# A change to a kernel

A Trainium2 kernel in raw Bass. Each change is traced through the code before it is run; then its result is given, and at the end why.

## The inputs

From the reference program:

~~~python
D_MODEL = 1024
BATCH = 1
SEQ = 256
DEPTH = 1
DEC_BATCH = 1
DEC_SEQ = 1024
PAST_LEN = 256
GRID_W = 64
D_ATT = 512
N_HEADS_ATT = 8
HEAD_DIM = 64
WIN_H = 8
WIN_W = 16
BAND_W = 2 * WIN_W
ATT_QBLOCK = 128
ATT_SCALE = HEAD_DIM ** -0.5
NEG_INF = -1e30
D_RG = 512
N_RG_BLOCKS = 8
RG_BLOCK = D_RG // N_RG_BLOCKS
CONV_W = 4
CONV_PAD_L = 2
CONV_PAD_R = 1
RG_C = 8.0
D_IN = 3 * D_ATT + 2 * D_RG
D_MIX = D_ATT + D_RG
N_KEYS = 128
N_EXPERTS = N_KEYS * N_KEYS
PEER_HEADS = 8
PEER_D_KEY = 256
PEER_D_HALF = PEER_D_KEY // 2
PEER_TOPK = 16
PEER_CHUNK = 128
RMS_EPS = 1e-6
kernel_name = "hybrid_natten_rglru_peer_diffusion_step"
_drawn_inputs = setup_inputs
def setup_inputs(seed: int = 0) -> dict:
    key = jax.random.key(seed)
    ks = jax.random.split(key, 26)
    nrm = lambda k, shape, s: jax.random.normal(k, shape, jnp.float32) * s
    lam_u = jax.random.uniform(ks[18], (DEPTH, 2, D_RG), jnp.float32, minval=0.9, maxval=0.999)
    return {
        "x_prompt": nrm(ks[0], (BATCH, SEQ, D_MODEL), 1.0),
        "x_sample": nrm(ks[1], (DEC_BATCH, DEC_SEQ, D_MODEL), 1.0),
        "c": nrm(ks[2], (DEC_BATCH, D_MODEL), 1.0),
        "cache_k": nrm(ks[3], (DEC_BATCH, DEPTH, PAST_LEN, N_HEADS_ATT, HEAD_DIM), 1.0),
        "cache_v": nrm(ks[4], (DEC_BATCH, DEPTH, PAST_LEN, N_HEADS_ATT, HEAD_DIM), 1.0),
        "state_rglru": nrm(ks[5], (DEC_BATCH, DEPTH, 2, D_RG), 0.5),
        "c_ctx": nrm(ks[6], (D_MODEL,), 1.0),
        "w_mod": nrm(ks[7], (DEPTH, D_MODEL, 6 * D_MODEL), 0.5 * D_MODEL ** -0.5),
        "b_mod": nrm(ks[8], (DEPTH, 6 * D_MODEL), 0.02),
        "norm_mix_w": 1.0 + nrm(ks[9], (DEPTH, D_MODEL), 0.02),
        "w_in": nrm(ks[10], (DEPTH, D_MODEL, D_IN), D_MODEL ** -0.5),
        "rpb": nrm(ks[11], (DEPTH, N_HEADS_ATT, 2 * WIN_H - 1, 2 * WIN_W - 1), 0.1),
        "conv_w": nrm(ks[12], (DEPTH, CONV_W, D_RG), CONV_W ** -0.5),
        "conv_b": nrm(ks[13], (DEPTH, D_RG), 0.02),
        "rg_w_a": nrm(ks[14], (DEPTH, 2, N_RG_BLOCKS, RG_BLOCK, RG_BLOCK), RG_BLOCK ** -0.5),
        "rg_b_a": nrm(ks[15], (DEPTH, 2, D_RG), 0.02),
        "rg_w_i": nrm(ks[16], (DEPTH, 2, N_RG_BLOCKS, RG_BLOCK, RG_BLOCK), RG_BLOCK ** -0.5),
        "rg_b_i": nrm(ks[17], (DEPTH, 2, D_RG), 0.02),
        "rg_lambda": jnp.log(lam_u) - jnp.log1p(-lam_u),
        "w_out": nrm(ks[19], (DEPTH, D_MIX, D_MODEL), D_MIX ** -0.5),
        "norm_ffn_w": 1.0 + nrm(ks[20], (DEPTH, D_MODEL), 0.02),
        "peer_w_q": nrm(ks[21], (DEPTH, D_MODEL, PEER_HEADS * PEER_D_KEY), D_MODEL ** -0.5),
        "peer_sub_keys": nrm(ks[22], (DEPTH, 2, N_KEYS, PEER_D_HALF), PEER_D_HALF ** -0.5),
        "peer_u": nrm(ks[23], (DEPTH, N_EXPERTS, D_MODEL), D_MODEL ** -0.5),
        "peer_v": nrm(ks[24], (DEPTH, N_EXPERTS, D_MODEL), 0.5),
        "norm_f_w": 1.0 + nrm(ks[25], (D_MODEL,), 0.02),
    }
def setup_inputs(seed=0):
    import zlib
    import numpy as np
    out = dict(_drawn_inputs(seed))
    spreads = {}
    factors = {'cache_k': 3.426,
     'cache_v': 2.861,
     'state_rglru': 6.07,
     'norm_mix_w': 2.859,
     'rpb': 8.0,
     'rg_b_a': 8.0,
     'rg_b_i': 6.837,
     'norm_ffn_w': 4.646,
     'norm_f_w': 2.803}
    for name, (base, spread) in spreads.items():
        noise = np.random.default_rng([zlib.crc32(name.encode()), seed]).standard_normal(out[name].shape)
        drawn = base * np.exp(spread * noise) if base else spread * noise
        out[name] = __import__('jax').numpy.asarray(drawn.astype(out[name].dtype))
    for name, factor in factors.items():
        out[name] = (out[name] * factor).astype(out[name].dtype)
    return out
~~~

## The kernel

This version passes the check below. Parts that the changes do not touch are left out, as marked.

~~~python
import itertools
from contextlib import ExitStack
from dataclasses import dataclass
import numpy as np
import concourse.bass as bass
from concourse import mybir
FP32 = mybir.dt.float32
FP32R = mybir.dt.float32r
BF16 = mybir.dt.bfloat16
U32 = mybir.dt.uint32
I32 = mybir.dt.int32
ALU = mybir.AluOpType
# ... lines 13 to 15 left out
D = 1024
KD = D // P
# ... lines 18 to 21 left out
DENSE_TILES = 4
GATHER_TILES = TILES - DENSE_TILES
CONTEXT_GATHER = 2
PLACE_DOTS = 32
# ... lines 26 to 34 left out
N_KEYS = 128
PEER_HEADS = 8
TOPK = 16
SLOTS = PEER_HEADS * TOPK
# ... lines 39 to 59 left out
        self.engine, self.semaphore, self.n = engine, semaphore, 0
# ... lines 61 to 82 left out
    def sem(self, name):
        semaphore = self.stack.enter_context(self.nc.semaphore(f"{self.stage}_{name}"))
        self.semaphores.append(semaphore)
        return semaphore
# ... lines 87 to 91 left out
        for semaphore in self.semaphores:
# ... lines 93 to 277 left out
        last = nc.tensor.matmul(row_ps[g * MOD_ROWS:(g + 1) * MOD_ROWS, :], keep["silu"][:, k, :], slab(k),
                                start=(k < 4), stop=(k >= 4), tile_position=(0, g * MOD_ROWS))
# ... lines 280 to 295 left out
KEY_RING = 4
# ... lines 297 to 300 left out
class Ahead:
    def __init__(self, keep, signals):
        self.row_in = [signals.sem(f"ahead_in{n}") for n in range(KEY_RING)]
        self.dots = signals.sem("ahead_dots")
# ... lines 305 to 309 left out
class Edge:
    def __init__(self, scope, signals):
        self.u_raw = scope.sb("u_raw", [P, 2, KD, P])
        self.u_id = scope.sb("u_id", [P, 2, KEYS_PER_ROUND], I32)
        self.dot = scope.sb("dot", [P, 2, KEYS_PER_ROUND])
        self.act_row = scope.sb("act_row", [P, SLOTS])
        self.h2_in = signals.sem("edge_h2_in")
        self.late_row = [self.u_raw[:, n, :, :].rearrange("p k n -> p (k n)") for n in range(LATE_RING - 4)]
        self.late_in = [signals.sem(f"edge_late_in{n}") for n in range(LATE_RING)]
# ... lines 319 to 324 stand in the diff
    if n >= KEY_RING:
        pool.wait_ge(ahead.dots, n - KEY_RING + 1)
    nc.gpsimd.indirect_dma_start(
        out=ahead.row[:, n % KEY_RING, :], out_offset=None, in_=io["u_rows"],
        in_offset=bass.IndirectOffsetOnAxis(ap=ahead.keep["expert_id"].cut(n, n + 1), axis=0))\
      .then_inc(ahead.row_in[n % KEY_RING], 16)
def key_dot(nc, ahead, dve, n):
    row = ahead.row[:, n % KEY_RING, :]
    dve.wait_ge(ahead.row_in[n % KEY_RING], 16 * (n // KEY_RING) + 16)
    nc.vector.tensor_tensor_reduce(out=row, in0=row, in1=ahead.x[:, n // SLOTS - ahead.first, :], scale=1.0, scalar=0.0,
                                   op0=ALU.mult, op1=ALU.add, accum_out=ahead.keep["dot"][:, n:n + 1])\
      .then_inc(ahead.dots, 1)
VALUE_GROUPS = 3
LATE_GROUPS = 14
class Values:
    GROUPS = P // 4
    def __init__(self, scope, signals, out, last_row):
# ... lines 342 to 348 left out
        self.row_in = [signals.sem(f"val_row_in{n}") for n in range(VALUE_GROUPS)]
        self.zeroed = signals.sem("val_zeroed")
        self.factor_ready = signals.sem("val_factor_ready")
        self.turned = signals.sem("val_turned")
        self.spread_ready = signals.sem("val_spread_ready")
        self.done = signals.sem("val_done")
        self.out_ready = signals.sem("val_out_ready")
        self.stored = signals.sem("val_stored")
# ... lines 357 to 365 left out
def factor_spread(nc, val, act, k, ps):
    act.wait_ge(val.turned, k + 1)
    act.wait_ge(val.zeroed, 1)
# ... lines 369 to 398 left out
def values_store(val, sp, k, target):
    sp.wait_ge(val.out_ready, k + 1)
    sp.dma_start(target.rearrange("p (k n) -> p k n", k=4), val.out).then_inc(val.stored, 16)
# ... lines 402 to 407 left out
class Early:
    def __init__(self, signals, name, k_ctx=None, first_bank=None):
# ... lines 410 to 412 left out
        self.slab_in = [[signals.sem(f"{name}_slab_in{b}{n}") for n in range(2)] for b in range(self.count)]
        self.k_in = signals.sem(f"{name}_k_in")
# ... lines 415 to 428 left out
def projection_and_rg_lru(nc, io, keep, g, hT, fused, v, early, ahead=None, units=(), spare=None, front=None):
    w_mod = io["w_mod"].rearrange("(j p) n -> p j n", p=P)
    context = g is CTX
    NT, TILES_G, CH = g.tokens, g.tiles, g.chunks
    C = len(CH)
# ... lines 434 to 438 left out
    RING = 2 * C
    with Scope(nc, f"proj_{g.name}") as s:
# ... lines 441 to 539 left out
        def _(pe):
# ... lines 541 to 588 left out
            for slot in range(SLOTS_PER_SLAB):
                gate_products(RG_TILES - 1, slot)
                for u in v_units(slot):
# ... lines 592 to 596 left out
                    else:
                        pe.wait_ge(v_taken, u - RING + 1)
# ... lines 599 to 683 left out
        def _(dve):
# ... lines 685 to 687 left out
            z, acc, z2, tmp = [work[:, n, :, :] for n in range(4)]
# ... lines 689 to 707 left out
            def dots(count):
# ... lines 709 to 735 left out
            def tile(ct, is_last):
# ... lines 737 to 759 left out
                if context:
                    edge = (NT - 1, 0)
# ... lines 762 to 783 left out
def attention(nc, io, keep, g, fused, v, catT, early, ahead=None, units=()):
# ... lines 785 to 798 left out
    with Scope(nc, f"att_{g.name}") as s:
# ... lines 800 to 816 left out
        v_in = s.sem("v_in")
        bias_in = [s.sem(f"bias_in{n}") for n in range(PAIRS)]
        bias_ready = s.sem("bias_ready")
        zeroed = s.sem("zeroed")
# ... lines 821 to 825 left out
        o_made = s.sem("o_made")
# ... lines 827 to 836 left out
        if not context:
            @block.sync
            def _(sp):
                for q in range(PAIRS):
# ... lines 841 to 843 left out
                    if q == 0:
                        sp.dma_start(v_ctx[:, :, :], io["v_ctx"].rearrange("l p n -> p l n")).then_inc(v_in, 16)
# ... lines 846 to 863 left out
        def _(pe):
# ... lines 865 to 889 left out
            def weigh(i):
                n, j = STEPS[i]
                _, key0, _, width, _ = QUERIES[n]
                pe.wait_ge(probT_ready, 2 * i + 2)
                if i:
                    pe.wait_ge(placed, i)
                chunks = parts(width)
                for c, (at, w) in enumerate(chunks):
                    for half in range(2):
                        cut = slice((2 * j + half) * HD, (2 * j + half + 1) * HD)
                        if at < width:
                            values = v[0:w, at // P + key0 // P, cut]
                        else:
                            values = v[:, at // P, cut] if context else v_ctx[:, (at - width) // P, cut]
                        last = nc.tensor.matmul(o_ps[64 * half:64 * half + 64, 0:P], values,
                                                probT[0:w, (2 * i + half) % TURNED, c, :],
                                                start=(c == 0), stop=(c == len(chunks) - 1))
                last.then_inc(o_made, 1)
# ... lines 908 to 921 left out
            for i in range(len(STEPS)):
# ... lines 923 to 928 left out
                if i == 1 and not context:
                    pe.wait_ge(v_in, 16)
# ... lines 931 to 935 left out
        def _(act):
# ... lines 937 to 943 left out
            def move(i, half):
                n, j = STEPS[i]
                h, width = 2 * i + half, QUERIES[n][3]
                keys = parts(width)
                act.wait_ge(prob_turned, h + 1)
                if i >= 2:
                    act.wait_ge(o_made, i - 1)
# ... lines 951 to 972 left out
        def _(dve):
            nc.vector.memset(zeros[:, :], 0.0).then_inc(zeroed, 1)
# ... lines 975 to 977 left out
            def dots(i):
                for _ in range(DOTS * (i + 1) // len(STEPS) - DOTS * i // len(STEPS)):
                    key_dot(nc, ahead, dve, dots_left.pop(0))
            def lowest(i):
# ... lines 982 to 985 left out
                if i == 0:
                    dve.wait_ge(zeroed, 1)
                for half in range(2):
# ... lines 989 to 992 left out
                    target = low_ctx if width else low
# ... lines 994 to 1024 left out
            def place(i):
                n, j = STEPS[i]
                at = g.at + QUERIES[n][0] * P
                dve.wait_ge(o_made, i + 1)
# ... lines 1029 to 1040 left out
def out_projection(nc, io, keep, g, catT, scratch, ahead=None, units=(), queries=None):
# ... lines 1042 to 1044 left out
    with Scope(nc, f"out_{g.name}") as s:
# ... lines 1046 to 1084 left out
        def _(sp):
# ... lines 1086 to 1095 left out
            sp.dma_start(scratch["gate"][:, cnd, :], gate[1][:, :]).then_inc(gate_out, 16)
            if queries:
                queries.load(io, sp)
            for i in range(PAIRS):
                for j in range(2):
                    sp.wait_ge(x1_ready, 2 * i + j + 1)
                    sp.dma_start(scratch["x1"][g.first + 2 * i + j], x1[:, j, :]).then_inc(x1_out[j], 16)
                if i + 1 < PAIRS:
                    load_x(i + 1)
                if not context and 2 * i + 2 == DENSE_TILES + 2:
                    sp.wait_ge(h2_ready, DENSE_TILES)
                    sp.dma_start(scratch["h2T"], catT[:, :, 0:DENSE_TILES * P]).then_inc(h2_out, 16)
# ... lines 1108 to 1152 left out
        def _(act):
# ... lines 1154 to 1174 left out
            if queries:
                made = keep["dot"][:, 0:CONTEXT_GATHER * SLOTS]
                act.wait_ge(ahead.dots, CONTEXT_GATHER * SLOTS)
                nc.scalar.activation(made, made, ACT.Gelu).then_inc(queries.gelu_ready, 1)
        @block.vector
        def _(dve):
            nc.vector.memset(eps[:, :], EPS).then_inc(eps_ready, 1)
            dots_left = list(units)
            def dots(count):
# ... lines 1184 to 1235 left out
class Queries:
    def __init__(self, scope, signals):
# ... lines 1238 to 1240 left out
        self.slab_in = [signals.sem(f"queries_slab_in{n}") for n in range(2)]
        self.keys_in = signals.sem("queries_keys_in")
        self.gelu_ready = signals.sem("queries_gelu_ready")
# ... lines 1244 to 1252 left out
        last = nc.tensor.matmul(q_ps[:, 0:width], slab[:, k, ct * P:(ct + 1) * P], h2T[:, k, at:at + width],
                                start=(k == 0), stop=(k == KD - 1))
# ... lines 1255 to 1257 left out
def routing(nc, io, keep, g, h2T, scratch, routes, ahead=None, val=None, early=None, queries=None, front=None):
# ... lines 1259 to 1261 left out
    C = len(CH)
# ... lines 1263 to 1274 left out
    with Scope(nc, f"route_{g.name}") as s:
# ... lines 1276 to 1325 left out
        def _(sp):
# ... lines 1327 to 1342 left out
            if not context:
                for i in range(NG):
                    sp.wait_ge(h2_ready, i + 1)
                    sp.dma_start(scratch["h2"][i], h2[:, i % 2, :]).then_inc(h2_out[i % 2], 16)
# ... lines 1347 to 1476 left out
        def _(dve):
# ... lines 1478 to 1589 left out
            if val:
                nc.vector.memset(val.spread[:, :], 0.0).then_inc(val.zeroed, 1)
# ... lines 1592 to 1632 left out
def place_weights(nc, io, keep, scratch, routes, ahead, edge):
    first, second, weight = routes
    UNITS = PEER_HEADS // 2 * LATENT_TILES
    BATCH, BATCHES = 4, 4
# ... lines 1637 to 1641 left out
    with Scope(nc, "place") as s:
# ... lines 1643 to 1652 left out
        out = edge.late_row[0]
# ... lines 1654 to 1668 left out
        factor_ready = s.sem("factor_ready")
        column_ready = s.sem("column_ready")
        values_done = s.sem("values_done")
        late_ready = s.sem("late_ready")
# ... lines 1673 to 1679 stand in the diff
        def tile_target(t):
            return scratch["g"].rearrange("r a t h e n -> a r t (h e n)")[:, :, t, :]
        def tile_grid(t):
            return grid[t % 2][:, :].rearrange("p (r x) -> p r x", x=2 * P)
        def half_target(h, lo, hi):
            return scratch["g"].rearrange("r a t h e n -> a r t h (e n)")[:, lo:hi, LAST_TILE, h, :]
        def half_grid(h, lo, hi):
            return grid[LAST_TILE % 2][:, :].rearrange("p (h r x) -> p h r x", h=2, x=P)[:, h, lo:hi, :]
        def tokens_in_grid(t, first):
# ... lines 1689 to 1693 left out
            return by_half[:, :, :, at:at + BATCH]
# ... lines 1695 to 1701 left out
        def _(pool):
            def gather_late(rows):
                for i in rows:
# ... lines 1705 to 1709 left out
                    nc.gpsimd.indirect_dma_start(
                        out=late_row[i % LATE_RING], out_offset=None, in_=io["v_rows"].rearrange("a b n -> (a b) n"),
                        in_offset=bass.IndirectOffsetOnAxis(ap=keep["value_id"].cut(at, at + 1), axis=0))\
                      .then_inc(edge.late_in[i % LATE_RING], 16)
# ... lines 1714 to 1725 left out
        def _(dve):
# ... lines 1727 to 1743 left out
            def body(t, m, before):
# ... lines 1745 to 1768 left out
                if before == 0:
                    dve.wait_ge(edge.x_in[0], 16)
# ... lines 1771 to 1774 left out
        def _(pe):
# ... lines 1776 to 1782 left out
            def late_products(g):
                pe.wait_ge(column_ready, g + 1)
                for i in range(4 * g, 4 * g + 4):
                    pe.wait_ge(edge.late_in[i % LATE_RING], 16 * (i // LATE_RING) + 16)
# ... lines 1787 to 1811 left out
        def _(act):
# ... lines 1813 to 1827 left out
            def late_values(before):
                if before % 2 == 0 and before // 2 + 1 < LATE_GROUPS:
                    factor_column(before // 2 + 1)
                if before == LATE_STEPS:
                    act.wait_ge(values_done, LATE_GROUPS)
                    nc.scalar.dma_start(keep["acc"][:, :, :].rearrange("p t n -> p (t n)").rearrange("p (k n) -> p k n", k=KD),
                                        scratch["h2T"]).then_inc(edge.h2_in, 16)
                    nc.scalar.activation(out, v_ps[:, :], ACT.Copy).then_inc(late_ready, 1)
                    act.wait_ge(late_ready, 1)
                    for t in range(4):
                        rows = slice(QUAD * t + GROUPS[0], QUAD * (t + 1))
                        nc.scalar.dma_start(scratch["ffn"][CTX.first + 1][rows, :], out[rows, :]).then_inc(late_stored, 16)
                if before == LATE_STEPS + 2:
                    act.wait_ge(late_stored, 64)
                    for n in range(2):
                        nc.scalar.dma_start(edge.u_raw[:, n, :, :], io["uT"][n]).then_inc(edge.u_in[n], 16)
# ... lines 1844 to 1863 left out
            def copy_batches(step, batches):
                t, m = step // STEPS, step % STEPS
                for b in batches:
                    act.wait_ge(made, BATCHES * step + b + 1)
                    nc.scalar.activation(tokens_in_grid(t, m * STEP + b * BATCH),
                                         ps[b][:, :].rearrange("p (t r e) -> p r e t", t=BATCH, e=2), ACT.Copy)\
# ... lines 1870 to 1882 left out
            nc.scalar.dma_start(half_target(1, FIRST_PAIRS, N_KEYS // 2), half_grid(1, FIRST_PAIRS, N_KEYS // 2))\
              .then_inc(edge.g_rest, 16)
        @block.sync
        def _(sp):
            sp.dma_start(ahead.x[:, 0, :], scratch["h2"][0]).then_inc(edge.x_in[0], 16)
            for t in range(LAST_TILE):
# ... lines 1889 to 1900 stand in the diff
    LATENT_GATHER = GATHER_TILES - CONTEXT_GATHER
    BATCH, RING = 8, KEY_RING
    GROUPS = P // 4
    FIRST, TURN = 8, SLOTS // BATCH
    WIDE = (SLOTS - PLACE_DOTS) // FIRST
    LAST = FIRST + (LATENT_GATHER - 1) * TURN
    with Scope(nc, "exp") as s:
# ... lines 1908 to 1910 left out
        with Scope(nc, "exp_whole") as first:
            v_whole = [first.sb(f"v{parity}", [P, PAIR, D]) for parity in range(2)]
            w_whole = [first.sb(f"w{parity}", [P, PAIR, TOK]) for parity in range(2)]
        v = [[s.sb(f"v_hi{parity}", [P, PAIR, D], FP32R)] for parity in range(2)]
        w = [[s.sb(f"w_hi{parity}", [P, PAIR, TOK], FP32R)] for parity in range(2)]
        g_raw = s.sb("g_raw", [P, 2 * DENSE_TILES, 2, P // 2])
        acc = keep["acc"]
        h2T = acc[:, :, :].rearrange("p t n -> p (t n)").rearrange("p (k n) -> p k n", k=KD)
        u_raw, u_id, dot, act_row = edge.u_raw, edge.u_id, edge.dot, edge.act_row
# ... lines 1920 to 1928 left out
        v_raw = s.sb("v_raw", [P, 2, D])
        for parity in range(2):
            v[parity].append(s.sb(f"v_lo{parity}", [P, PAIR, D], FP32R))
            w[parity].append(s.sb(f"w_lo{parity}", [P, PAIR, TOK], FP32R))
        a_ps = [s.psum(f"a_ps{n}", [P, SLAB]) for n in range(2)]
        o_ps = [s.psum(f"o_ps{n}", [P, 2, SLAB]) for n in range(2)]
        v_ps = s.psum("v_ps", [P, D])
        x_hi_ready = s.sem("x_hi_ready")
        xT_ready = s.sem("xT_ready")
        zeroed = s.sem("zeroed")
# ... lines 1939 to 1944 stand in the diff
        v_hi_ready = s.sem("v_hi_ready")
        v_ready = s.sem("v_ready")
        a_made = s.sem("a_made")
        hidden_ready = s.sem("hidden_ready")
        weighted = s.sem("weighted")
        w_hi_ready = s.sem("w_hi_ready")
        w_ready = s.sem("w_ready")
        o_made = s.sem("o_made")
        added = s.sem("added")
        x_in = edge.x_in
        key_in = [s.sem(f"key_in{n}") for n in range(RING)]
        wide_in = [s.sem(f"wide_in{n}") for n in range(WIDE)]
        value_in = [s.sem(f"value_in{n}") for n in range(2)]
        dots = s.sem("dots")
# ... lines 1959 to 1971 left out
        def walk(engine, body):
# ... lines 1973 to 1977 left out
            for k in range(LATENT_GATHER - 1):
                body(FIRST + TURN * k, 0, "both", k + 1, 0)
                body(FIRST + TURN * k + 1, 1, "both", None, 1)
                with engine.Fori(1, TURN // 2) as i:
                    body(FIRST + TURN * k + 2 * i, 0, "both", None, 2 * i)
                    body(FIRST + TURN * k + 2 * i + 1, 1, "both", None, 2 * i + 1)
            body(LAST, 0, "last", LATENT_GATHER, 0)
            body(LAST + 1, 1, "last", None, 1)
            with engine.Fori(1, FIRST // 2) as i:
# ... lines 1987 to 1989 left out
        def at_least(r, n):
            return not isinstance(r, int) or r >= n
        def key_units(r, mode):
            if mode == "keys":
                return [PLACE_DOTS + WIDE * r + j for j in range(WIDE)]
            if mode in ("both", "last"):
                return [BATCH * r + (SLOTS - BATCH * FIRST) + j for j in range(BATCH)]
# ... lines 1997 to 2008 stand in the diff
            if mode in ("both", "last"):
                return [2 * r - 2 * FIRST + i for i in range(2)]
            return []
        def value_turns(r, mode):
            if mode in ("both", "last"):
                return [r - FIRST, r - FIRST]
            return []
        @block.sync
        def _(sp):
            def load_u(n, e):
                if at_least(n, 2):
                    sp.wait_ge(u_ready, n - 1)
                sp.dma_start(u_raw[:, e, :, :], io["uT"][n]).then_inc(u_in[e], 16)
            def body(r, parity, mode, tile, _):
                if mode == "end":
                    sp.wait_ge(dots, SLOTS * LATENT_GATHER + HALF_SLOTS + RING)
                    load_early(io, keep, scratch, ahead, edge, sp)
# ... lines 2026 to 2047 stand in the diff
                if tile is not None and tile >= 2:
                    store(tile - 2)
                if mode == "both" and tile is not None and tile + 1 < LATENT_GATHER:
                    sp.wait_ge(dots, SLOTS * tile + RING)
                    sp.dma_start(xs[(tile + 1) % 2], scratch["h2"][tile + 1]).then_inc(x_in[(tile + 1) % 2], 16)
            def store(k):
                sp.wait_ge(out_ready, k + 2)
                sp.dma_start(scratch["ffn"][k + DENSE_TILES], out[:, :]).then_inc(out_stored, 16)
# ... lines 2056 to 2059 left out
        def _(pe):
            pe.sem_inc(a_made, 2)
            pe.sem_inc(values_done, 2)
            def body(r, parity, mode, tile, _):
# ... lines 2064 to 2078 left out
                if mode != "end":
                    for e in range(PAIR):
# ... lines 2081 to 2083 left out
                        for k in range(KD):
                            if isinstance(r, int) and n == 0:
                                pe.wait_ge(xT_ready, k + 1)
# ... lines 2087 to 2099 left out
                            turn.then_inc(factor_turned, 1)
                if at_least(r, 1):
                    g = r - 1
                    whole = mode == "keys" or isinstance(r, int) and r == FIRST
# ... lines 2104 to 2110 stand in the diff
                    for t in range(DENSE_TILES):
                        pe.wait_ge(added, DENSE_TILES * (g + 1) + t - 1)
                        for e in range(PAIR):
                            for part, xp in () if whole else ((0, 0), (0, 1), (1, 0)):
                                for c in range(2):
                                    mm = nc.tensor.matmul(
                                        o_ps[t % 2][:, c, :], w[1 - parity][part][:, e, t * P:(t + 1) * P],
                                        v[1 - parity][xp][:, e, c * SLAB:(c + 1) * SLAB],
                                        start=(e == 0 and part == 0 and xp == 0), stop=(e == 1 and part == 1))
                            for c in range(2) if whole else ():
                                mm = nc.tensor.matmul(
                                    o_ps[t % 2][:, c, :], w_whole[1 - parity][:, e, t * P:(t + 1) * P],
                                    v_whole[1 - parity][:, e, c * SLAB:(c + 1) * SLAB], start=(e == 0), stop=(e == 1))
                        mm.then_inc(o_made, 1)
# ... lines 2125 to 2128 left out
        def _(act):
# ... lines 2130 to 2132 left out
            act.sem_inc(v_hi_ready, PAIR * FIRST)
            act.sem_inc(w_hi_ready, PAIR * FIRST)
# ... lines 2135 to 2139 left out
            act.wait_ge(edge.h2_in, 16)
# ... lines 2141 to 2143 left out
            nc.scalar.activation(act_row[:, 0:PLACE_DOTS],
                                 keep["dot"][:, CONTEXT_GATHER * SLOTS:CONTEXT_GATHER * SLOTS + PLACE_DOTS], ACT.Gelu)
            def body(r, parity, mode, tile, local):
                if mode == "end":
                    return
# ... lines 2149 to 2155 stand in the diff
                        take_out(tile - 2)
                    act.wait_ge(a_made, n + 1 + 2)
                    if mode == "keys":
                        if at_least(r, 1):
                            act.wait_ge(weighted, n - 1)
                    else:
                        if isinstance(r, int) and r == FIRST:
                            act.wait_ge(weighted, n - 1)
# ... lines 2164 to 2166 left out
                    if mode != "keys":
                        act.wait_ge(weighted, n + 1)
                        nc.scalar.activation(w[parity][0][:, e, :], hidden[:, e, :], ACT.Copy).then_inc(w_hi_ready, 1)
                keys = key_units(r, mode) if mode != "last" else []
                if keys:
                    at = PLACE_DOTS + WIDE * r if mode == "keys" else BATCH * local
                    target = act_row[:, at:at + len(keys)] if isinstance(at, int) else act_row[:, bass.ds(at, len(keys))]
                    act.wait_ge(dots, keys[-1] + 1 + RING)
                    act.sem_inc(passed, 1)
                    nc.scalar.activation(target, dot[:, parity, 0:len(keys)], ACT.Gelu).then_inc(gelu_ready, 1)
# ... lines 2177 to 2182 left out
        def _(pool):
            def body(r, parity, mode, tile, _):
# ... lines 2185 to 2187 left out
                keys, groups = key_units(r, mode), value_groups(r, mode)
                if keys:
                    at = keys[0] - (SLOTS - HALF_SLOTS) if mode == "last" else keys[0]
                    c.step(nc.gpsimd.tensor_copy(u_id[:, parity, 0:len(keys)],
                                                 keep["expert_id"].latent_from(at, len(keys))))
                if groups:
                    c.step(nc.gpsimd.tensor_copy(
                        v_id[:, parity, 0:4 * len(groups)],
# ... lines 2196 to 2200 left out
                at_switch = mode == "both" and isinstance(r, int) and r == FIRST
                values = moves[4:] if at_switch else moves
                moves = moves[0:4] if at_switch else []
                for j, n in enumerate(keys):
                    moves.append(("key", j, n, 0))
                    if len(keys) == len(values) or j % 3 != 2:
                        moves += values[0:1]
                        del values[0:1]
                moves += values
# ... lines 2210 to 2216 stand in the diff
                            in_=io["u_rows"] if mode != "last" else io["v_rows"].rearrange("a b n -> (a b) n"),
                            in_offset=bass.IndirectOffsetOnAxis(ap=u_id[:, parity, j:j + 1], axis=0))\
                          .then_inc(landed, 16)
                    else:
                        if t == 0:
                            pool.wait_ge(values_done, n + 1)
                            if at_switch:
                                pool.wait_ge(dots, SLOTS - WIDE + 4 * j + 8 + RING)
                            pool.sem_inc(passed, 1)
                        nc.gpsimd.indirect_dma_start(
                            out=value_row[:, 4 * (j % 2) + t, :], out_offset=None,
                            in_=io["v_rows"].rearrange("a b n -> (a b) n"),
                            in_offset=bass.IndirectOffsetOnAxis(ap=v_id[:, parity, 4 * j + t:4 * j + t + 1], axis=0))\
# ... lines 2230 to 2233 left out
        def _(dve):
            dve.sem_inc(w_ready, 2 + PAIR * FIRST)
            dve.sem_inc(v_ready, PAIR * FIRST)
            dve.sem_inc(added, DENSE_TILES)
            dve.sem_inc(dots, RING + PLACE_DOTS)
# ... lines 2239 to 2244 left out
            for k in range(KD):
                dve.wait_ge(x_hi_ready, k + 1)
                nc.vector.tensor_tensor(xT[1][:, k, :], h2T[:, k, :], f32(xT[0][:, k, :]), ALU.subtract).then_inc(xT_ready, 1)
            split_u(1, 1)
            key_tile = [0]
            def body(r, parity, mode, tile, local):
# ... lines 2251 to 2253 left out
                keys = list(zip(range(WIDE), key_units(r, mode), key_turns(r, mode)))
# ... lines 2255 to 2257 left out
                wide = mode == "keys"
                def dot_product():
# ... lines 2260 to 2271 left out
                    nc.vector.tensor_tensor_reduce(out=row, in0=row, in1=x, scale=1.0, scalar=0.0, op0=ALU.mult, op1=ALU.add,
                                                   accum_out=dot[:, parity, j:j + 1]).then_inc(dots, 1)
                def late_value(j, n, turn):
# ... lines 2275 to 2278 left out
                    if j == 0 and tile is not None:
                        dve.wait_ge(factor_ready, tile)
                        nc.vector.tensor_scalar(late_sum, row, own_factor, None, ALU.mult).then_inc(dots, 1)
                    else:
                        dve.wait_ge(dots, n + RING)
                        nc.vector.scalar_tensor_tensor(late_sum, row, own_factor, late_sum, ALU.mult, ALU.add)\
                          .then_inc(dots, 1)
# ... lines 2286 to 2300 left out
                def spread():
# ... lines 2302 to 2309 left out
                    column = columns[:, q:q + 1] if isinstance(q, int) else columns[:, bass.ds(q, 1)]
                    four = factorT[:, 4 * q:4 * q + 4] if isinstance(q, int) else factorT[:, bass.ds(4 * q, 4)]
# ... lines 2312 to 2314 left out
                def weigh(e):
                    if not last:
                        n = 2 * r + e
                        dve.wait_ge(g_in, 16 * r + 16)
                        dve.wait_ge(hidden_ready, n + 1 + 2)
                        target = w_whole[parity][:, e, :] if wide else hidden[:, e, :]
                        nc.vector.tensor_tensor(target.rearrange("p (t n) -> p t n", n=P // 2),
# ... lines 2322 to 2333 stand in the diff
                        split_u(2 * r + 2 + e, e)
                def add_tile(back, t):
                    if at_least(r, back):
                        g = r - back
                        dve.wait_ge(o_made, DENSE_TILES * g + t + 1)
                        dve.wait_ge(added, DENSE_TILES * g + t + 1)
                        nc.vector.tensor_tensor(acc[:, t, :], o_ps[t % 2][:, :, :].rearrange("p c n -> p (c n)"),
                                                acc[:, t, :], ALU.add).then_inc(added, 1)
                if isinstance(r, int) and r == 1:
                    dve.wait_ge(zeroed, 1)
                    for half in range(2):
                        rows = slice(half * HALF_SLOTS, (half + 1) * HALF_SLOTS)
                        nc.vector.tensor_copy(pair_first[rows, :], keep["iota"][rows, half:2 * PAIR_GROUPS:2])\
                          .then_inc(pairs_ready, 1)
# ... lines 2348 to 2354 stand in the diff
                    spread()
# ... lines 2356 to 2374 stand in the diff
                if last:
                    k = LATENT_GATHER - 1
                    dve.wait_ge(values_done, GROUPS * k + PAIR_GROUPS + 2)
                    dve.wait_ge(dots, SLOTS * LATENT_GATHER + HALF_SLOTS + RING)
                    dve.wait_ge(out_stored, 16 * k + 16)
                    nc.vector.tensor_tensor(out[:, :], v_ps[:, :], late_sum, ALU.add).then_inc(out_ready, 1)
                    add_tile(1, DENSE_TILES - 2)
                    add_tile(1, DENSE_TILES - 1)
            walk(dve, body)
EARLY_TILES = 3
def load_early(io, keep, scratch, ahead, edge, sp):
    for t in range(EARLY_TILES):
        sp.dma_start(ahead.row[:, t, :], scratch["x1"][t]).then_inc(edge.early_in, 16)
    sp.dma_start(ahead.row[:, EARLY_TILES, :], scratch["gate"][:, LATENT_COND, :]).then_inc(edge.early_in, 16)
    sp.dma_start(keep["second_x"], io["norm_f"].partition_broadcast(P)).then_inc(edge.early_in, 16)
def final_norm(nc, io, keep, scratch, ahead, edge):
    RING = 4
    LATE = range(DENSE_TILES, TILES)
    BY_POOL = (4, 5, 6, 7)
    with Scope(nc, "last") as s:
# ... lines 2395 to 2406 left out
        y_out = [s.sem(f"y_out{n}") for n in range(RING)]
# ... lines 2408 to 2421 left out
        def _(sp):
            sp.dma_start(x1[:, EARLY_TILES, :], scratch["x1"][EARLY_TILES]).then_inc(x1_in, 16)
            for t in LATE:
                if t == LATENT_TILES:
                    sp.dma_start(gate[1], scratch["gate"][:, CONTEXT_COND, :]).then_inc(gate_in, 16)
                sp.dma_start(f[:, t, :], scratch["ffn"][t]).then_inc(late_in[t - DENSE_TILES], 16)
                sp.dma_start(x1[:, t, :], scratch["x1"][t]).then_inc(late_in[t - DENSE_TILES], 16)
            for t in range(TILES):
                sp.wait_ge(y_ready, t + 1)
                sp.dma_start(io["y"][t * P:(t + 1) * P, :], y[:, t % RING, :]).then_inc(y_out[t % RING], 16)
            for j in range(RING):
                sp.wait_ge(y_out[j], 16 * len(range(j, TILES, RING)))
        @block.gpsimd
        def _(pool):
            pool.wait_ge(edge.early_in, 16 * (EARLY_TILES + 2))
# ... lines 2437 to 2449 left out
        def _(dve):
            nc.vector.memset(eps[:, :], EPS).then_inc(eps_ready, 1)
            dve.wait_ge(edge.early_in, 16 * (EARLY_TILES + 2))
# ... lines 2453 to 2469 left out
            for t in range(TILES):
# ... lines 2471 to 2475 left out
                if t >= RING:
                    dve.wait_ge(y_out[t % RING], 16 * (t // RING))
                nc.vector.scalar_tensor_tensor(y[:, t % RING, :], dense(t), rstd[:, t:t + 1], norm_w, ALU.mult, ALU.mult)\
                  .then_inc(y_ready, 1)
ROOM = {"x1": (TILES, P, D), "h2T": (P, KD, DENSE_TILES * P), "g": (N_KEYS // 2, P, DENSE_TILES, 2, 2, P // 2),
        "h2": (GATHER_TILES - CONTEXT_GATHER, P, D), "gate": (P, 2, D), "ffn": (TILES, P, D)}
def program(nc, io):
    scratch = {name: nc.dram_tensor(f"scratch_{name}", shape, FP32).ap() for name, shape in ROOM.items()}
    with Scope(nc, "keep") as s:
# ... lines 2485 to 2498 left out
        keep["acc"] = s.sb("acc", [P, DENSE_TILES, D])
# ... lines 2500 to 2534 left out
        with Scope(nc, "edge") as e:
            edge = Edge(e, s)
# ... lines 2537 to 2545 left out
    arrays, io = laid_out(inputs), {}
    for name, a in arrays.items():
        io[name] = nc.dram_tensor(f"in_{name}", a.shape, mybir.dt.from_np(a.dtype), kind="ExternalInput").ap()
    for name, shape in OUTPUTS.items():
        io[name] = nc.dram_tensor(f"out_{name}", shape, FP32, kind="ExternalOutput").ap()
# ... lines 2551 to 2595 left out
~~~

## The check

Each version is built for the chip and then run in the instruction-level simulator with its race detector on. The run must end, and the outputs must be finite and agree with the reference within bounds. A version can fail by a data race, a semaphore race, a deadlock, NaN or inf, wrong values, a read of memory that it has not written, or a refusal by the build. The simulator fills memory that was never written with NaN and refuses most reads of bytes that still belong to an earlier tile.

## Change 1, to the kernel above

~~~diff
--- before.py
+++ after.py
@@ -319,6 +319,7 @@
         self.u_in = [signals.sem(f"edge_u_in{n}") for n in range(2)]
         self.x_in = [signals.sem(f"edge_x_in{n}") for n in range(2)]
         self.g_first = signals.sem("edge_g_first")
+        self.g_half = signals.sem("edge_g_half")
         self.g_rest = signals.sem("edge_g_rest")
         self.early_in = signals.sem("edge_early_in")
 def gather_keys(nc, io, ahead, pool, n):
@@ -1673,7 +1674,6 @@
         late_stored = s.sem("late_stored")
         placed = s.sem("placed")
         stored = [s.sem(f"stored{n}") for n in range(2)]
-        half_stored = s.sem("half_stored")
         block = s.block(clear=True)
         LAST_TILE = DENSE_TILES - 1
         HALF_TOKENS = P // 2
@@ -1889,12 +1889,11 @@
                 sp.wait_ge(placed, (t + 1) * PER_TILE)
                 sp.dma_start(tile_target(t), tile_grid(t)).then_inc(stored[t % 2], 16)
             sp.wait_ge(placed, LAST_TILE * PER_TILE + PER_TILE // 2)
-            sp.dma_start(half_target(0, 0, N_KEYS // 2), half_grid(0, 0, N_KEYS // 2)).then_inc(half_stored, 16)
+            sp.dma_start(half_target(0, 0, N_KEYS // 2), half_grid(0, 0, N_KEYS // 2)).then_inc(edge.g_half, 16)
             sp.wait_ge(placed, DENSE_TILES * PER_TILE)
             sp.dma_start(half_target(1, 0, FIRST_PAIRS), half_grid(1, 0, FIRST_PAIRS)).then_inc(edge.g_first, 16)
             sp.wait_ge(stored[0], 32)
             sp.wait_ge(stored[1], 16)
-            sp.wait_ge(half_stored, 16)
 def experts(nc, io, keep, scratch, ahead, edge):
     ROUNDS, PAIR = N_KEYS // 2, 2
     TOK = DENSE_TILES * P
@@ -1939,6 +1938,7 @@
         pairs_ready = s.sem("pairs_ready")
         u_in = edge.u_in
         v_in = [s.sem(f"v_in{n}") for n in range(2)]
+        whole_in = [[s.sem(f"whole_in{parity}{e}") for e in range(PAIR)] for parity in range(2)]
         g_in = s.sem("g_in")
         u_hi_ready = s.sem("u_hi_ready")
         u_ready = s.sem("u_ready")
@@ -1997,12 +1997,12 @@
             return []
         def key_turns(r, mode):
             if mode == "keys":
-                return [r - 1 for j in range(WIDE)] if at_least(r, 1) else [j // RING for j in range(WIDE)]
+                return [r for j in range(WIDE)]
             if mode in ("both", "last"):
-                return [BATCH // RING * r + WIDE // RING - BATCH // RING * FIRST + j // RING for j in range(BATCH)]
+                return [BATCH // RING * r - BATCH // RING * FIRST + j // RING for j in range(BATCH)]
             return []
         def key_slot(r, j, mode):
-            if mode == "keys" and at_least(r, 1):
+            if mode == "keys":
                 return (key_row[:, j, :] if j < RING else value_row[:, j - RING, :]), wide_in[j]
             return key_row[:, j % RING, :], key_in[j % RING]
         def value_groups(r, mode):
@@ -2026,22 +2026,31 @@
                     return
                 if tile == 0:
                     sp.dma_start(xs[1], scratch["h2"][1]).then_inc(x_in[1], 16)
-                for e in range(PAIR):
+                def load_g():
+                    if at_least(r, 1):
+                        sp.wait_ge(weighted, 2 * r)
+                    else:
+                        sp.wait_ge(edge.g_half, 16)
+                        sp.wait_ge(edge.g_first, 16)
+                    sp.dma_start(g_raw[:, :, :, :], scratch["g"][r].rearrange("a t h e n -> a (t h) e n")).then_inc(g_in, 16)
+                if mode == "keys":
+                    if at_least(r, 1):
+                        load_g()
+                    load_u(2 * r + 2, 0)
+                    load_u(2 * r + 3, 1)
+                    if not at_least(r, 1):
+                        load_g()
+                    if at_least(r, 2):
+                        sp.wait_ge(o_made, DENSE_TILES * (r - 1))
+                    for e in range(PAIR):
+                        n = 2 * r + e
+                        sp.dma_start(v_whole[parity][:, e, :], io["v_rows"][:, n, :]).then_inc(whole_in[parity][e], 16)
+                for e in range(PAIR if mode != "keys" else 0):
                     n = 2 * r + e
-                    if mode == "keys":
-                        if e == 0 and at_least(r, 2):
-                            sp.wait_ge(o_made, DENSE_TILES * (r - 1))
-                        target = v_whole[parity][:, e, :]
-                    else:
-                        sp.wait_ge(v_ready, n - 1)
-                        target = v_raw[:, e, :]
-                    sp.dma_start(target, io["v_rows"][:, n, :]).then_inc(v_in[e], 16)
+                    sp.wait_ge(v_ready, n - 1)
+                    sp.dma_start(v_raw[:, e, :], io["v_rows"][:, n, :]).then_inc(v_in[e], 16)
                     if e == 1:
-                        if at_least(r, 1):
-                            sp.wait_ge(weighted, 2 * r)
-                        else:
-                            sp.wait_ge(edge.g_first, 16)
-                        sp.dma_start(g_raw[:, :, :, :], scratch["g"][r].rearrange("a t h e n -> a (t h) e n")).then_inc(g_in, 16)
+                        load_g()
                     load_u(n + 2, e)
                 if isinstance(r, int) and r == 1:
                     sp.wait_ge(edge.g_rest, 16)
@@ -2104,7 +2113,7 @@
                     if whole:
                         pe.wait_ge(weighted, 2 * g + 2)
                         for e in range(PAIR):
-                            pe.wait_ge(v_in[e], 16 * g + 16)
+                            pe.wait_ge(whole_in[1 - parity][e], 8 * g + (8 if parity == 0 else 16))
                     else:
                         pe.wait_ge(w_ready, 2 * g + 2 + 2)
                         pe.wait_ge(v_ready, 2 * g + 2)
@@ -2149,7 +2158,7 @@
                 for e in range(PAIR):
                     n = 2 * r + e
                     if mode != "keys":
-                        act.wait_ge(v_in[e], 16 * r + 16)
+                        act.wait_ge(v_in[e], 16 * r + 16 - 16 * FIRST)
                         act.wait_ge(o_made, DENSE_TILES * (r - 1))
                         nc.scalar.activation(v[parity][0][:, e, :], v_raw[:, e, :], ACT.Copy).then_inc(v_hi_ready, 1)
                     if e == 0 and tile is not None and tile >= 2:
@@ -2210,7 +2219,9 @@
                 for what, j, n, t in moves:
                     if what == "key":
                         row, landed = key_slot(r, j, mode)
-                        pool.wait_ge(dots, n + 1 + RING - WIDE if mode == "keys" and at_least(r, 1) and (at_least(r, 2) or j >= RING) else n + 1)
+                        if mode == "keys" and not at_least(r, 1) and j == RING:
+                            pool.wait_ge(edge.g_half, 16)
+                        pool.wait_ge(dots, n + 1 + RING - WIDE if mode == "keys" and at_least(r, 1) else n + 1)
                         pool.sem_inc(passed, 1)
                         nc.gpsimd.indirect_dma_start(
                             out=row, out_offset=None,
@@ -2322,12 +2333,12 @@
                                                 hidden[:, e, :].rearrange("p (t n) -> p t n", n=P // 2), g_raw[:, :, e, :],
                                                 ALU.mult).then_inc(weighted, 1)
                 def split_w(e):
-                    if not last and not wide:
+                    if not last:
                         dve.wait_ge(w_hi_ready, 2 * r + e + 1)
                         nc.vector.tensor_tensor(w[parity][1][:, e, :], hidden[:, e, :], f32(w[parity][0][:, e, :]),
                                                 ALU.subtract).then_inc(w_ready, 1)
                 def split_v(e):
-                    if not last and not wide:
+                    if not last:
                         split(v[parity][1][:, e, :], v_raw[:, e, :], v[parity][0][:, e, :], v_hi_ready, v_ready, 2 * r + e)
                 def next_u(e):
                     if not last:
@@ -2348,7 +2359,18 @@
                 if mode == "last" and new_tile:
                     dve.wait_ge(pairs_ready, 2)
                 DOT = dot_product
-                add_tile(2, DENSE_TILES - 2)
+                if wide:
+                    add_tile(2, DENSE_TILES - 1)
+                    DOT(); DOT(); DOT(); DOT()
+                    weigh(0)
+                    if isinstance(r, int) and r == 0:
+                        dve.wait_ge(xT_ready, KD)
+                        nc.vector.memset(acc[:, :, :], 0.0).then_inc(zeroed, 1)
+                    DOT(); next_u(0); DOT(); DOT(); weigh(1); DOT(); next_u(1)
+                    add_tile(1, 0); DOT(); DOT(); add_tile(1, 1); DOT(); DOT(); add_tile(1, 2)
+                    return
+                if not (isinstance(r, int) and r == FIRST):
+                    add_tile(2, DENSE_TILES - 2)
                 factors(); DOT()
                 add_tile(2, DENSE_TILES - 1)
                 if not new_tile:
@@ -2356,19 +2378,12 @@
                 DOT(); split_v(0)
                 if not new_tile:
                     spread()
-                if wide:
-                    DOT(); DOT()
                 DOT(); weigh(0)
-                if isinstance(r, int) and r == 0:
-                    dve.wait_ge(xT_ready, KD)
-                    nc.vector.memset(acc[:, :, :], 0.0).then_inc(zeroed, 1)
                 if new_tile:
                     factors_turned()
                     spread(); spread()
                 DOT(); split_w(0); spread()
                 next_u(0)
-                if wide:
-                    DOT(); DOT()
                 DOT(); split_v(1); weigh(1); DOT(); split_w(1); spread()
                 next_u(1)
                 DOT(); add_tile(1, 0); DOT(); add_tile(1, 1)
~~~

### Trace

1. Hunks in the diff's order.
- Edge: new semaphore `edge.g_half`.
- place: `half_stored` is removed, the half-0 store of the last tile increments `edge.g_half`, and the closing `sp.wait_ge(half_stored, 16)` goes.
- experts: four new semaphores `whole_in[parity][e]`.
- `key_turns`: keys mode gives `r`, later modes lose `WIDE // RING`.
- `key_slot`: round 0 also uses the wide slots (`key_row[0:4]`, `value_row[0:8]`, `wide_in`).
- SP: new `load_g`; keys rounds issue g and u first, then `v_whole` on `whole_in`.
- PE: the whole products wait on `whole_in`.
- ACT: the `v_in` count drops by `16 * FIRST`.
- Pool: a `g_half` wait at r=0, j=4, and a simpler `dots` condition.
- DVE: `split_w` and `split_v` lose `not wide`, a separate wide body is added, and one `add_tile` is skipped at `FIRST`.

2. Constants. SLOTS=128, WIDE=(128-32)//8=12, RING=4, FIRST=8, PAIR=2. Keys rounds are r=0..7. The start of `walk` is left out, so `r` may be a register in some keys rounds; the new counts are linear in `r`.

3. `whole_in` counts. Round r loads `v_whole[r%2]`, so `whole_in[g%2][e]` reaches 16*(g//2+1) with round g. PE in round r has g=r-1 and waits on `whole_in[1 - parity]`.
- r=1, parity 1, g=0: 0+16=16, one load.
- r=2, parity 0, g=1: 8+8=16.
- r=3, g=2: 16+16=32.
- r=8, parity 0, g=7: 56+8=64, four loads (rounds 1, 3, 5, 7).
Can two loads be in flight on one semaphore? The load of round r follows `sp.wait_ge(o_made, DENSE_TILES * (r - 1))`. That means the products of g=r-2 are done, and they waited for the previous load on that semaphore. The same line frees `v_whole[parity]` for overwriting.

4. `v_in`. Only rounds from 8 on increment it. ACT at r=8 waits 128+16-128=16, at r=63 waits 896, which is 56 loads. SP's `v_ready >= n - 1` at r=8 is 15 and 16, met by the preset 16. `v_raw` is written for the first time there, as before.

5. `load_g`. At r=0 it waits for `g_half` and `g_first`. The stores of tiles 0 to 2 are covered by the kept waits on `stored[0]` and `stored[1]` on the same SP queue. The Trainium skill (DMA: Bandwidth & Descriptors) states that a DMA reading what another wrote needs that DMA's completion wait, and `sp.wait_ge(edge.g_half, 16)` is that wait for half 0 of every pair. For r>=1, `weighted >= 2r` frees `g_raw` and keeps one load in flight on `g_in`. The `g_rest` wait at r=1 is kept and still precedes round 2's load.

6. The removed wait also protected the source. `grid[1]` half 0 may still be read by the DMA when experts allocates over it. Half 1 already stays in flight across the boundary (`g_first`, `g_rest`). Writers that could meet half 0:
- `g_raw` and `v_whole` at r=0 both follow `load_g()` and so the `g_half` wait.
- `value_row` gathers at r=0 follow the new Pool wait at j==RING.
- `w_whole` is written after `g_in >= 16`, which follows `load_g`.
- `u_raw` is in the edge scope; `xs[1]`, `key_row`, `xT`, the u splits and `hidden` have unprinted addresses.
The sizes of `grid` and the allocations in lines 1643 to 1652, 1908 to 1910 and 1920 to 1928 are left out, so overlap cannot be settled.

7. Half 1 against `value_row` at r=0. Before, `value_row` was first written at r=1, after `dots >= n + 1`, which followed DVE's round 0 and so `g_first`. Now only `g_half` orders its first gathers (j=4 to 7). Is `value_row` over half 1, still read by `g_first` or `g_rest`? The old r=1 gathers had no `g_rest` wait on Pool, yet most of half 1 leaves on `g_rest`, which limits the overlap to half 0 or to the first pairs. The addresses are left out. `v_whole[0]` at r=0 now follows `g_first`, which is later than before.

8. Key slots and turns. `dots` is preset to RING+PLACE_DOTS=36, and dot n raises it to n+5.
- r=0: n=32..43, Pool waits `n + 1`. n=32..35 pass at once; n=36 needs 37, the first dot. DVE needs slot 0 only for that dot, so no cycle forms.
- r=1, n=44: 44+1+4-12=37, dot 32 done, the reader of slot 0.
- r=7, j=11, n=127: 120, dot 115 done, slot 11 of round 6.
`wide_in[j]` gains 16 per round from r=0, so turn r fits a wait of 16*turn+16. `key_in` is now first used at r=8: turn 2*8-16+j//4 = 0, 1. The old offset 3 counted the three trips of round 0, which are gone. At r=8, n=128, `dots >= 129` means dot 124 done, past dot 116..119 in `key_row`. The consuming wait in lines 2260 to 2271 is left out.

9. `add_tile` sequence. The wide body of round r adds (r-2, 3), then (r-1, 0), (r-1, 1), (r-1, 2).
- r=1: (0,0), (0,1), (0,2). r=2: (0,3), (1,0..2). r=7: (5,3), (6,0..2).
- r=8: (6,2) is skipped, then (6,3), (7,0), (7,1). r=9: (7,2), (7,3), (8,0), (8,1).
Each tile is added once, in order 4g+t, so `added` is 4 plus the tiles done. PE waits `4(g+1)+t-1`: g=0, t=2 needs 5, tile (0,0) added, which frees `o_ps[0]`. g=1, t=0 needs 7, tile (0,2); t=1 needs 8, tile (0,3).

10. Cycles. `add_tile(1, 2)` in round r needs PE's tile (r-1, 2), which needs `weighted >= 2r` (round r-1) and (r-1, 0) added, both earlier on DVE. PE's tile (r-1, 3) needs (r-1, 1). PE round r starts with the a products, which need the u splits from round r-1. SP round r waits `weighted >= 2r`, `u_ready >= 2r+1, 2r+2` (DVE round r-1), then `o_made >= 4(r-1)` (PE round r-1). DVE's `next_u` in round r needs SP's u loads of round r, issued before the `o_made` wait. `weigh(0)` at r=0 needs `g_in`, issued after `load_u(2, 0)` and `load_u(3, 1)`, whose `u_ready >= 1, 2` come from the splits ahead of `walk`. No wait points forward onto itself.

11. `w_whole[parity]` overwrite. `weigh` in round r writes what PE read for g=r-2. `add_tile(2, 3)` opens the body and waits `o_made >= 4(r-2)+4`, all four tiles. At r=8, `split_w` writes the lo parts after `add_tile(2, 3)` as before.

12. Calls dropped from the wide path: `factors`, `factors_turned`, `spread`, `split_v`, `split_w`. The splits were disabled for wide rounds. `value_groups` is empty in keys mode; the bodies of `factors` and `spread` are left out, so a counting side effect at tile 0 cannot be seen. DOT calls number 4+1+2+1+2+2=12=WIDE. The memset of `acc` keeps its `xT_ready >= KD` wait, and round 1 waits `zeroed` before the first add. The `return` follows the r==1 `pair_first` copies.

13. Neighbours on DVE. `add_tile(1, t)` touch separate tiles of `acc`, each behind `added`. `weigh(0)` and `weigh(1)` write separate `e`. The `dot[:, parity]` reuse wait lies in unprinted lines, and the new body reorders nothing against ACT's Gelu count.

14. Weighing. All printed counts agree and no cycle appears. The riskiest accesses are the early writes in experts over `grid[1]` while the half-0 store is in flight; those shown are closed by `sp.wait_ge(edge.g_half, 16)` and `pool.wait_ge(edge.g_half, 16)`. A data race through an unprinted overlap remains possible. The forecast is a pass.

Verdict before the run: it passes the check (chance of passing: 66 in 100).

### Result

The version passed the check. It also gave the right result on a Trainium2 chip.

## Why change 1 passed

A near version failed with a semaphore race:

~~~text
SemaphoreRace: PE (I-15431) waits for semaphore $220 exp_v_in0 >= 16, which can be met by SP (I-14739) (incremented it to 16) and also by SP (I-14747) (incremented it to 32): on hardware the wait may pass after either.
~~~

From that version to this one:

~~~diff
--- before.py
+++ after.py
@@ -1939,4 +1939,5 @@
         u_in = edge.u_in
         v_in = [s.sem(f"v_in{n}") for n in range(2)]
+        whole_in = [[s.sem(f"whole_in{parity}{e}") for e in range(PAIR)] for parity in range(2)]
         g_in = s.sem("g_in")
         u_hi_ready = s.sem("u_hi_ready")
@@ -2044,5 +2045,5 @@
                     for e in range(PAIR):
                         n = 2 * r + e
-                        sp.dma_start(v_whole[parity][:, e, :], io["v_rows"][:, n, :]).then_inc(v_in[e], 16)
+                        sp.dma_start(v_whole[parity][:, e, :], io["v_rows"][:, n, :]).then_inc(whole_in[parity][e], 16)
                 for e in range(PAIR if mode != "keys" else 0):
                     n = 2 * r + e
@@ -2113,5 +2114,5 @@
                         pe.wait_ge(weighted, 2 * g + 2)
                         for e in range(PAIR):
-                            pe.wait_ge(v_in[e], 16 * g + 16)
+                            pe.wait_ge(whole_in[1 - parity][e], 8 * g + (8 if parity == 0 else 16))
                     else:
                         pe.wait_ge(w_ready, 2 * g + 2 + 2)
@@ -2158,5 +2159,5 @@
                     n = 2 * r + e
                     if mode != "keys":
-                        act.wait_ge(v_in[e], 16 * r + 16)
+                        act.wait_ge(v_in[e], 16 * r + 16 - 16 * FIRST)
                         act.wait_ge(o_made, DENSE_TILES * (r - 1))
                         nc.scalar.activation(v[parity][0][:, e, :], v_raw[:, e, :], ACT.Copy).then_inc(v_hi_ready, 1)
~~~

The weakest place is the pair of `v_whole` buffers. SP loads `v_whole[parity]` in keys round r after `sp.wait_ge(o_made, DENSE_TILES * (r - 1))`, issued only from r=2, so the loads of rounds 0 and 1 can be in flight together.

In the near version both incremented `v_in[e]`. PE's `pe.wait_ge(v_in[e], 16 * g + 16)` at g=0 asks for 16, which either load could fill: the message names PE (I-15431) and SP's I-14739 and I-14747, the e=0 loads of rounds 0 and 1, since each keys round adds 16 to `exp_v_in0` once. The rule comes from the Trainium skill (DMA: Bandwidth & Descriptors): two DMAs in flight on one semaphore let the later one's completions fill the count of a wait for the first alone, and its advice is one semaphore per in-flight buffer. The message agrees.

The original kernel shared `v_in[e]` too and passed. The waits printed between its e=0 loads of rounds 0 and 1, on `u_ready` and `edge.g_first`, do not follow the v loads either. In the new order round 1's waits on `weighted` and `u_ready` do not imply that round 0's loads landed.

`then_inc(whole_in[parity][e], 16)` gives each buffer its semaphore. The load of round r+2 follows `o_made >= 4(r+1)`, the products of g=r, which waited for round r's load. PE's counts are 16, 16, 32 for g=0, 1, 2 and 64 for g=7. `v_in` starts at r=8, where ACT waits 128+16-128=16.

The trace in hindsight. The forecast was right, and step 3 decided it: one load in flight per `whole_in` semaphore, closed by the `o_made` wait.

Step 11 holds: at r=8 `add_tile(2, 3)` waits `o_made >= 28`, the products of g=6, which were the last to read `w_whole[0]`; PE reads `w_whole[1]` for g=7 in round 8. Step 7 misquotes the old wait: the `value_row` slots of round 1 (j >= 4) waited for `n + 1 + RING - WIDE`, and they followed all dots of round 0 only because Pool had already waited for `dots >= 48` at j=3.

Steps 6, 7, 8, 12 and 13 rested on left-out lines; step 7 guessed the overlap of `value_row` with half 1. The run found no race over `grid[1]` and no lost count from the dropped `factors` and `spread` calls; the chip run gave right values.

To carry over. When a change reorders the DMA issues inside a double-buffered loop, check for each completion semaphore which wait stands between two consecutive increments, above all on trips 0 and 1 where a guard such as `at_least(r, 2)` skips the wait.
